# A change to a kernel

A Trainium2 kernel in raw Bass. Each change is traced through the code before it is run; then its result is given, and at the end why.

## The inputs

From the reference program:

~~~python
D_MODEL = 2048
BATCH = 1
SEQ = 256
DEPTH = 1
F32 = jnp.float32
CHUNK = 64
N_META = 16
N_MIXERS = 3
CONV_WIDTH = 31
MLA_HEADS = D_MODEL // 128
MLA_Q_LORA = D_MODEL // 4
MLA_KV_LORA = D_MODEL // 8
MLA_NOPE = 128
MLA_ROPE = 64
MLA_V = 128
ROPE_THETA = 10000.0
Q_BLOCK = 128
HGRN_HEAD_DIM = 128
HGRN_HEADS = D_MODEL // HGRN_HEAD_DIM
HGRN_BLOCK = 16
N_EXPERTS = 32
N_GROUPS = 4
EXPERTS_PER_GROUP = N_EXPERTS // N_GROUPS
TOP_K = 2
EXPERT_FF = D_MODEL // 4
MOE_BLOCK = 256
DEEPNORM_ALPHA = (2 * DEPTH) ** 0.25
DEEPNORM_BETA = (8 * DEPTH) ** -0.25
N_CONV_LAYERS = len(range(0, DEPTH, N_MIXERS))
N_MLA_LAYERS = len(range(1, DEPTH, N_MIXERS))
N_HGRN_LAYERS = len(range(2, DEPTH, N_MIXERS))
LN_EPS = 1e-5
RMS_EPS = 1e-6
kernel_name = 'hybrid_chunk_causal_conv_mla_hgrn2_moe'
~~~

The reference program's inputs, by name, type and shape:

~~~text
x: float32 [1, 256, 2048]
meta_tokens: float32 [16, 2048]
ln_mix_g: float32 [1, 2048]
ln_mix_b: float32 [1, 2048]
ln_ffn_g: float32 [1, 2048]
ln_ffn_b: float32 [1, 2048]
conv_pw1_w: float32 [1, 2048, 4096]
conv_pw1_b: float32 [1, 4096]
conv_dw_w: float32 [1, 31, 2048]
conv_dw_b: float32 [1, 2048]
conv_ln_g: float32 [1, 2048]
conv_ln_b: float32 [1, 2048]
conv_pw2_w: float32 [1, 2048, 2048]
conv_pw2_b: float32 [1, 2048]
mla_wdq: float32 [0, 2048, 512]
mla_q_norm_g: float32 [0, 512]
mla_wuq: float32 [0, 512, 3072]
mla_wdkv: float32 [0, 2048, 320]
mla_kv_norm_g: float32 [0, 256]
mla_wukv: float32 [0, 256, 4096]
mla_wo: float32 [0, 2048, 2048]
hgrn_w_in: float32 [0, 2048, 8192]
hgrn_lb_logits: float32 [1, 2048]
hgrn_norm_g: float32 [0, 128]
hgrn_wo: float32 [0, 2048, 2048]
router_w: float32 [2048, 32]
router_b: float32 [32]
moe_w_gate: float32 [1, 32, 2048, 512]
moe_w_up: float32 [1, 32, 2048, 512]
moe_w_down: float32 [1, 32, 512, 2048]
~~~

## The kernel

This version passes the check below. Parts that the changes do not touch are left out, as marked.

~~~python
import concourse.bass as bass
from concourse import mybir
from concourse.bass import ds
from contextlib import ExitStack
D = 2048
SEQ = 256
META = 16
LEN = META + SEQ
TAPS = 31
E = 32
GROUPS = 4
PER = E // GROUPS
FF = 512
P = 128
KT = D // P
TT = SEQ // P
SLOTS = 64
BLOCKS = SEQ // SLOTS
ALPHA = 2.0 ** 0.25
LN_EPS = 1e-5
PAD = TAPS - 1 - META
PAR = 5 + TAPS
# ... lines 23 to 25 left out
W1_CHUNKS = 2 * KT
W_CHUNKS = W1_CHUNKS + KT
QUAD = 4
QUADS = E // QUAD
PW2_LEAD = 2
MID_QUAD = 4
N_CONSTS = 9
# ... lines 33 to 38 stand in the diff
AFTER_LOGITS = 24
TERMS = 17
PAIR_OF = (0, 1, 2, 1)
# ... lines 42 to 48 stand in the diff
    f32r = mybir.dt.float32r
    ALU, ACT, AX = mybir.AluOpType, mybir.ActivationFunctionType, mybir.AxisListType
    ctx = ExitStack()
    with ctx:
        def sb(name, shape, dt=f32):
            return ctx.enter_context(nc.sbuf_tensor(name, shape, dt))
        def sem(name):
            return ctx.enter_context(nc.semaphore(name))
# ... lines 57 to 65 left out
        s_hi = xT_r[:, :, 0:SEQ]
        xT = ring_xT[:, RING * 2048:RING * 2048 + KT * LEN].rearrange("p (k t) -> p k t", t=LEN)
        squares = xT[:, :, 0:SEQ]
        hT = xT[:, :, 0:SEQ]
        s_lo = under("s_lo", [P, KT, SEQ])
        conv = sb("conv", [P, KT, SEQ])
# ... lines 72 to 76 left out
        h_lo_all = sb("h_lo_all", [P, 2, D])
        gain, bias = (conv[:, 8 * a:8 * a + 8, :].rearrange("p k t -> p (k t)") for a in range(2))
        gain_cols, bias_cols = sb("gain_cols", [P, KT]), sb("bias_cols", [P, KT])
        gain_k, bias_k = sb("gain_k", [P, KT]), sb("bias_k", [P, KT])
        row_sums = sb("row_sums", [P, 2, E])
        offset = sb("offset", [P, TT, E])
        par = sb("par", [P, KT * PAR])
        glu_sig = sb("glu_sig", [P, 2, LEN])
        u = sb("u", [P, 2, PAD + LEN])
        terms_r = under("terms_r", [P, TERMS, SEQ])
# ... lines 87 to 92 stand in the diff
        ident = sb("ident", [P, P])
        ident_alpha = sb("ident_alpha", [P, P])
        b2_cols = sb("b2_cols", [P, KT])
        b2_parts = sb("b2_parts", [P, 2, KT], f32r)
        ones_r = sb("ones_r", [P, P], f32r)
        before = sb("before", [P, P], bf16)
        ones_b = sb("ones_b", [P, P], bf16)
        rw = sb("rw", [P, KT * E])
        logit_parts = glu_sig[:, 0, 0:SEQ]
# ... lines 102 to 134 left out
        xgT = conv[:, :, :].rearrange("p k (i s) -> p k i s", i=QUAD)
# ... lines 136 to 140 left out
        midT = par[:, 0:256].rearrange("p (c s) -> p c s", c=2)
        result = ring[:, 0:TT, :]
        wd_end = wd.rearrange("e (f p) n -> e p f n", p=P)
        ps = ctx.enter_context(nc.psum_tensor("ps", [P, 8, 512], f32))
        def running(j):
            bank = 7 - j % 2
            return ps[:, bank, 0:SEQ], ps[:, bank, SEQ:2 * SEQ]
        def products_of(j):
            return terms[:, SUMMED * (j % 2):SUMMED * (j % 2) + SUMMED, :]
        ps_sums = ps[:, 0, SEQ:SEQ + 2 * E]
        ps_raw = ps[:, 6, 0:TT * E].rearrange("p (t e) -> p t e", t=TT)
        ps_score, ps_hot, ps_rank0 = (ps[:, 7, a * TT * E:(a + 1) * TT * E].rearrange("p (t e) -> p t e", t=TT)
                                      for a in range(3))
        small = 3 * TT * E
        gscore, gmark = (ps[:, 7, small + a * TT * GROUPS:small + (a + 1) * TT * GROUPS]
# ... lines 156 to 162 stand in the diff
        ROWS_BANK = (4, 6)
        ROWS_AT = (64, 96)
        ps_gu, ps_mid, ps_pT = ps[:, 0, :], ps[:, 1, 0:256], ps[:, 1, 256:512]
        ps_y, ps_x, ps_add = ps[:, 2:4, :], ps[:, 4:6, :], ps[:, 6:8, :]
        arrived = [sem(f"arrived{s}") for s in range(RING)]
        arrived_odd, arrived_h = sem("arrived_odd"), sem("arrived_h")
# ... lines 169 to 184 left out
        made = sem("made")
        begun = sem("begun")
        taps = sem("taps")
        pool_terms = sem("pool_terms")
        pooled = sem("pooled")
        sums = sem("sums")
        kept = sem("kept")
        ones_r_s = sem("ones_r_s")
        b2_hi, b2_lo, b2_rows_s = sem("b2_hi"), sem("b2_lo"), sem("b2_rows_in")
# ... lines 194 to 199 stand in the diff
        root_made = sem("root_made")
        pool_steps = sem("pool_steps")
        scaled = sem("scaled")
        silu_c = sem("silu_c")
        pw2 = sem("pw2")
# ... lines 205 to 245 left out
        def wait(eng, s, value):
            if isinstance(value, int) and value <= 0:
                return
            eng.wait_ge(s, value)
        w1_v = w1.rearrange("(p k) n -> p k n", k=KT)
        DVE_LOWS = (1,)
        def piece(c, q):
            size = KT // PIECES[c]
            return slice(q * size, (q + 1) * size)
        def by_rows(chunk):
            return chunk.rearrange("p (k n) -> p k n", k=KT)
        def first_rounded(eng, c, q):
            if q < PIECES[c] - 1:
                eng.wait_ge(w_first_hi[c], q + 1)
            else:
                eng.wait_ge(w_hi, c + 1)
        def low_made(eng, n):
            if isinstance(n, int) and n <= max(DVE_LOWS):
                if n in DVE_LOWS:
                    eng.wait_ge(w_lo_dve, DVE_LOWS.index(n) + 1)
                else:
                    eng.wait_ge(w_lo, n + 1 - sum(m < n for m in DVE_LOWS))
            else:
                eng.wait_ge(w_lo, n + 1 - len(DVE_LOWS))
# ... lines 270 to 278 left out
        LOADS = [("gate", 0, 0), ("up", 0, 2), ("gate", 1, 4), ("up", 1, 6), ("down", 0, 8), ("down", 1, 10)]
        def landed_before(s):
            return W_CHUNKS // RAW if s < RAW else 0
        def chunk_used(eng, s, items):
            if not (isinstance(items, int) and items <= 0):
# ... lines 284 to 289 stand in the diff
            return n_is(n, 1) or n_is(n, 2)
        def normed_in(k):
            return [a <= k < b for a, b in NORMED].index(True)
        def n_is_first(n):
            return isinstance(n, int) and n == 0
# ... lines 295 to 299 left out
        def load_quads(eng):
            eng.wait_ge(pairs_s, 1)
            return eng.value_load(quads_i[0:1, 0:1], min_val=QUADS, max_val=BLOCKS * QUADS)
        def load_last(eng):
            return eng.value_load(quads_i[0:1, 1:2], min_val=QUADS - 1, max_val=BLOCKS * QUADS - 1)
        def load_late(eng):
            return eng.value_load(quads_i[0:1, 3:4], min_val=MID_QUAD, max_val=(BLOCKS - 1) * QUADS + MID_QUAD)
        def load_late_adds(eng):
            return eng.value_load(quads_i[0:1, 4:5], min_val=16 * MID_QUAD - 8,
                                  max_val=16 * ((BLOCKS - 1) * QUADS + MID_QUAD) - 8)
        def load_last_adds(eng):
            return eng.value_load(quads_i[0:1, 2:3], min_val=16 * (QUADS - 1) - 8, max_val=16 * (BLOCKS * QUADS - 1) - 8)
        @block.sync
        def _(sp):
# ... lines 314 to 321 left out
            def pw1_chunks(i, xT_v=None):
                for c in range(8):
                    col = (c % 2) * D + (4 * i + c // 2) * P
                    if xT_v is not None and c < 2:
                        first_pieces(c, col, xT_v)
                        continue
# ... lines 328 to 331 left out
                    if xT_v is not None and c == 2:
                        sp.dma_start(par[:, :], par_in).then_inc(par_s, 16)
# ... lines 334 to 345 left out
            for dst, src in ((gain_k, ln1_g), (bias_k, ln1_b)):
                sp.dma_start(dst[:, :].rearrange("p (g c) -> p g c", g=2),
                             src.rearrange("o (g p c) -> p (o g) c", g=2, c=8)).then_inc(cols_s, 16)
# ... lines 349 to 356 left out
            sp.wait_ge(w_used, W1_CHUNKS)
# ... lines 358 to 378 left out
            def second_in_halves(e):
                for half in range(2):
# ... lines 381 to 384 left out
                    for w_v, slot in ((wg_v, 0), (wu_v, 2)):
                        src = w_v[ds(e, 1), 0, :, :].rearrange("o p n -> (o p) n")
                        sp.dma_start(ring[:, slot + half, :], src[:, half * 2048:(half + 1) * 2048]
                                     ).then_inc(arrived[slot + half], 16)
            def expert_chunks(n, e, q, after=None, own=False, ends=False):
# ... lines 390 to 396 left out
                for kind, a, s in LOADS:
# ... lines 398 to 410 left out
                    src = w_v[ds(e, 1), a, :, :].rearrange("o p n -> (o p) n")
# ... lines 412 to 428 left out
                    sp.dma_start(ring[:, s:s + 2, :].rearrange("p a n -> p (a n)"), src).then_inc(arrived[s], 16)
# ... lines 430 to 438 left out
            last = load_last(sp)
# ... lines 440 to 448 left out
            sp.wait_ge(freed[UP_END], QUAD * last + QUAD)
# ... lines 450 to 457 left out
        def _(pool):
            n_marks = [0]
            def mark(ins):
                n_marks[0] += 1
                ins.then_inc(marks, 1)
                pool.wait_ge(marks, n_marks[0])
            def const(ins):
                ins.then_inc(consts, 1)
# ... lines 466 to 487 left out
            def pool_sum(tile, j):
                part = products_of(j)
                last = isinstance(tile, int) and tile == KT - 1
# ... lines 491 to 494 left out
                nc.gpsimd.tensor_tensor(part[:, 0, :], part[:, 0, :], part[:, 1, :], ALU.add
                                        ).then_inc(pool_steps if last else pooled, 1)
# ... lines 497 to 508 left out
            def shift_tiles(a, b):
# ... lines 510 to 512 left out
                nc.gpsimd.tensor_tensor(part, part, shift.rearrange("p (o t) -> p o t", o=1)
                                        .broadcast_to([P, b - a, SEQ]), ALU.subtract).then_inc(centred, 1)
            def inverse_root(count, dst, var):
                pool.wait_ge(var_ready, count)
                nc.gpsimd.tensor_tensor(dst, var, minus_half[:, 0:dst.shape[1]], ALU.pow).then_inc(root_made, 1)
# ... lines 518 to 536 left out
            for n in range(W1_CHUNKS + 2, W_CHUNKS):
# ... lines 538 to 541 left out
            for n in range(4):
                t, g = n % 2, n // 2
                part = slice(8 * g, 8 * g + 8)
# ... lines 545 to 548 left out
            for n in range(4):
                t, g = n % 2, n // 2
                part = slice(8 * g, 8 * g + 8)
                nc.gpsimd.tensor_tensor(by_k(t, g), h_hi[:, t, part, :].bitcast(f32), h_lo[:, t, part, :].bitcast(f32),
                                        ALU.add).then_inc(h_sum, 1)
            inverse_root(1 + TT, rstd[:, :], mv[:, :, 1])
            pool.wait_ge(bias2_s, 16)
            for c in range(4):
                cols = slice(c * 512, (c + 1) * 512)
                pool.wait_ge(scaled_r, c + 1)
                nc.gpsimd.tensor_tensor(result[:, 1, cols], result[:, 1, cols], bias[:, cols], ALU.add
                                        ).then_inc(out_pool, 1)
        @block.scalar
        def _(act):
            def preload(func):
                act.preload_act_table(func)
            def high(n, c):
                act.wait_ge(arrived[raw_slot(c)], 16 * (n - c) // RAW + 16 * (c // RAW) + 16)
                wait(act, w_used, n - PARTS + 1)
                nc.scalar.activation(ring_r[:, hi_slot(c), :], ring[:, raw_slot(c), :], ACT.Copy
                                     ).then_inc(w_hi, 1)
            preload(ACT.Sigmoid)
            for c in range(2):
                for q in range(PIECES[c]):
                    ks, last = piece(c, q), q == PIECES[c] - 1
                    if c == 0:
                        act.wait_ge(xT_in_s[q], 16)
                        nc.scalar.activation(x_hi[:, ks, :], xT[:, ks, :], ACT.Copy).then_inc(x_hi_s, 1)
                    act.wait_ge(arrived[raw_slot(c)] if last else w_first_in[c][q], 16)
                    nc.scalar.activation(by_rows(ring_r[:, hi_slot(c), :])[:, ks, :],
                                         by_rows(ring[:, raw_slot(c), :])[:, ks, :], ACT.Copy
                                         ).then_inc(w_hi if last else w_first_hi[c], 1)
            for n in range(2, PARTS):
                high(n, n)
# ... lines 583 to 588 stand in the diff
                    last = isinstance(tile, int) and tile == KT - 1
                    at = tile * PAR
                    first = isinstance(tile, int) and tile == 0
                    def gate():
                        act.wait_ge(w_used, 2 * tile + 2)
                        wait(act, made, tile - 1)
                        nc.scalar.activation(glu_sig[:, j % 2, :], ps[:, 2 * PAIR_OF[j] + 1, 0:LEN], ACT.Sigmoid,
                                             bias=par[:, ds(at + 1, 1)]).then_inc(glu_s, 1)
                    if first:
                        gate()
                    elif isinstance(i, int) and j == 0:
                        gate()
# ... lines 601 to 607 stand in the diff
                    if not last and not first:
# ... lines 609 to 615 stand in the diff
                            ins = nc.scalar.activation(running(j)[m], u[:, j % 2, k:k + SEQ], ACT.Identity,
# ... lines 617 to 623 stand in the diff
                                                   scale=par[:, ds(at + 5 + k, 1)])
                    ins.then_inc(pool_terms, 1)
                    if first:
                        for m in range(2):
                            high(m + PARTS, m + PARTS)
                    if isinstance(tile, int) and 0 < tile <= SHIFT_TILES:
                        keep_before(i, j)
            def keep_before(i, j):
                tile = 4 * i + j - 1
                act.wait_ge(taps, tile * TILE_OPS + TILE_OPS)
                nc.scalar.activation(conv[:, ds(tile, 1), :].rearrange("p o t -> p (o t)"),
                                     running((j + 3) % 4)[1], ACT.Copy).then_inc(kept, 1)
            gates_of(0)
            act.wait_ge(consts, N_CONSTS)
            nc.scalar.activation(ones_r[:, :], ones[:, :], ACT.Copy).then_inc(ones_r_s, 1)
            gates_of(1)
# ... lines 640 to 655 stand in the diff
            nc.scalar.activation(newton, rstd_c, ACT.Square).then_inc(root_2, 1)
            nc.scalar.activation(minus_root, rstd_c, ACT.Copy, scale=-0.5).then_inc(root_2, 1)
            preload(ACT.Silu)
            for k in range(KT):
                if k == NORMED[-1][0]:
                    high(W1_CHUNKS + PARTS, PARTS)
                act.wait_ge(scaled, normed_in(k) + 1)
                nc.scalar.activation(conv[:, k, :], conv[:, k, :], ACT.Silu,
                                     scale=par[:, k * PAR + 3:k * PAR + 4],
                                     bias=par[:, k * PAR + 4:k * PAR + 5]).then_inc(silu_c, 1)
            act.wait_ge(cols_s, 64)
            for w, cols in enumerate((gain_k, bias_k)):
                nc.scalar.activation(ln_parts[:, w, 0, :], cols[:, :], ACT.Copy).then_inc(ln_hi, 1)
            for n in range(W1_CHUNKS + PARTS + 1, W_CHUNKS):
                high(n, n)
            preload(ACT.Sigmoid)
            for n in range(4, 4 * TT):
# ... lines 673 to 676 left out
                nc.scalar.activation(h[:, n // 4, n % 4 * 512:(n % 4 + 1) * 512], ps[:, n, :], ACT.Copy
                                     ).then_inc(raw_1, 1)
            for n in range(4):
                t, half = n // 2, n % 2
                act.wait_ge(hT_ps, n + 1)
                nc.scalar.activation(hT[:, 8 * half:8 * half + 8, t * P:(t + 1) * P],
                                     ps[:, 4 * t + 2 * half:4 * t + 2 * half + 2, :]
                                     .rearrange("p b (k c) -> p (b k) c", c=P), ACT.Copy).then_inc(hT_sb, 1)
            act.wait_ge(logits, 1)
            nc.scalar.activation(logit_parts[:, 0:P], ps[:, 0, 0:P], ACT.Copy).then_inc(logit_sb, 1)
            def high_rows(n):
                t, g = n % 2, n // 2
                act.wait_ge(normed, t + 1)
                nc.scalar.activation(h_hi[:, t, 8 * g:8 * g + 8, :], by_k(t, g), ACT.Copy).then_inc(h_hi_s, 1)
# ... lines 691 to 696 left out
            preload(ACT.Silu)
            def copy_x(i):
                chunk_used(act, UP_END, QUAD * i)
                for b in range(8):
                    act.wait_ge(x_ps, 8 * i + b + 1)
                    for k in (2 * b, 2 * b + 1):
                        ins = nc.scalar.activation(xgT[:, k, :, :].rearrange("p i s -> p (i s)"),
                                                   ps_x[:, b % 2, k % 2 * 256:(k % 2 + 1) * 256], ACT.Identity,
                                                   scale=gain_k[:, k:k + 1], bias=bias_k[:, k:k + 1])
                    ins.then_inc(x_sb, 1)
# ... lines 707 to 728 left out
            last = load_last(act)
# ... lines 730 to 737 left out
            act.wait_ge(add_ps, 16 * last + 8)
            for c in range(4):
# ... lines 740 to 742 left out
                if c == 1:
                    act.wait_ge(gain2_s, 16)
                    act.wait_ge(pT_sb, 2 * last + 2)
# ... lines 746 to 750 left out
            nc.scalar.activation(ps_gain[:, 2, :], gain[:, 2 * 512:3 * 512], ACT.Copy).then_inc(gain_ps, 1)
            act.wait_ge(rstd_2, 1)
            for c in range(4):
                act.wait_ge(centred_g, c + 1)
                part = result[:, 1, c * 512:(c + 1) * 512]
                nc.scalar.activation(part, part, ACT.Copy, scale=rstd[:, 1:2]).then_inc(scaled_r, 1)
        @block.vector
        def _(dve):
            n_step, n_root = [0], [0]
            def done(ins):
                n_step[0] += 1
                ins.then_inc(step, 1)
# ... lines 763 to 768 left out
            def refine(root, var, tmp, signal=None):
                done(nc.vector.tensor_tensor(tmp, root, root, ALU.mult))
                done(nc.vector.tensor_tensor(tmp, tmp, var, ALU.mult))
                done(nc.vector.tensor_scalar(tmp, tmp, -0.5, 1.5, ALU.mult, ALU.add))
                ins = nc.vector.tensor_tensor(root, root, tmp, ALU.mult)
                if signal is None:
                    done(ins)
                else:
                    ins.then_inc(signal, 1)
# ... lines 778 to 790 left out
            def make_u(tile):
                j = tile % 4
                dve.wait_ge(glu_s, tile + 1)
                nc.vector.scalar_tensor_tensor(
                    out=u[:, tile % 2, PAD:PAD + LEN], in0=ps[:, 2 * PAIR_OF[j], 0:LEN],
                    scalar=par[:, tile * PAR:tile * PAR + 1], in1=glu_sig[:, tile % 2, :],
                    op0=ALU.add, op1=ALU.mult).then_inc(made, 1)
            def conv_tile(tile):
# ... lines 799 to 808 stand in the diff
                                                   scalar=par[:, at + 5 + k:at + 6 + k], in1=dst,
                                                   op0=ALU.mult, op1=ALU.add).then_inc(taps, 1)
                if tile + 1 < KT:
# ... lines 812 to 822 stand in the diff
                if tile >= SHIFT_TILES:
                    dve.wait_ge(shifted, 1)
                    nc.vector.tensor_tensor(conv[:, tile, :], sums_ab[1], shift, ALU.subtract).then_inc(taps, 1)
                elif tile == 0:
                    nc.vector.tensor_copy(total_c, sums_ab[1]).then_inc(taps, 1)
                else:
                    nc.vector.tensor_tensor(total_c, sums_ab[1], total_c, ALU.add).then_inc(taps, 1)
# ... lines 830 to 832 left out
            def over_tiles(row, a, b):
                return row.rearrange("p (o t) -> p o t", o=1).broadcast_to([P, b - a, SEQ])
            def centre_tiles(c):
                a, b = NORMED[c]
                dve.wait_ge(centred, len(SHIFTED))
                part = conv[:, a:b, :]
                done(nc.vector.tensor_tensor(part, part, over_tiles(mean_sb, a, b), ALU.subtract))
            def scale_tiles(c):
                a, b = NORMED[c]
                part = conv[:, a:b, :]
                nc.vector.tensor_tensor(part, part, over_tiles(rstd_c, a, b), ALU.mult).then_inc(scaled, 1)
            def split_tiles(c):
                a, b = NORMED[c]
                dve.wait_ge(silu_c, b)
                nc.vector.tensor_copy(s_hi[:, a:b, :], conv[:, a:b, :]).then_inc(s_hi_s, 1)
                dve.wait_ge(s_hi_s, c + 1)
                nc.vector.tensor_tensor(s_lo[:, a:b, :], conv[:, a:b, :], s_hi[:, a:b, :].bitcast(f32),
                                        ALU.subtract).then_inc(s_lo_s, 1)
            dve.wait_ge(sums, 1)
            done(nc.vector.tensor_copy(mean_sb, ps_mean))
            done(nc.vector.tensor_tensor(newton, ps_mean, mean_sb, ALU.mult))
            dve.wait_ge(sums, 2)
            nc.vector.scalar_tensor_tensor(out=var_c, in0=ps_var, scalar=LN_EPS, in1=newton,
                                           op0=ALU.add, op1=ALU.subtract).then_inc(var_in, 1)
# ... lines 857 to 859 left out
            done(nc.vector.tensor_tensor(newton, newton, var_c, ALU.mult))
            dve.wait_ge(root_2, 2)
            done(nc.vector.scalar_tensor_tensor(out=rstd_c, in0=newton, scalar=-3.0, in1=minus_root,
                                                op0=ALU.add, op1=ALU.mult))
# ... lines 864 to 874 left out
            for cols, dst in ((bias_cols, bias_rw.rearrange("p (k e) -> p k e", e=E)), (gain_cols, rw_k)):
                nc.vector.tensor_tensor(dst, rw_k, cols[:, :].rearrange("p (k o) -> p k o", o=1)
                                        .broadcast_to([P, KT, E]), ALU.mult).then_inc(scaled_rw, 1)
            dve.wait_ge(scaled_rw, 2)
            for a, part in enumerate((bias_rw, rw[:, :])):
                nc.vector.tensor_reduce(row_sums[:, a, :], part.rearrange("p (k e) -> p e k", e=E), AX.X,
                                        ALU.add).then_inc(rows_sum_in, 1)
# ... lines 882 to 885 left out
            def norm_stats(t):
                for c in range(4 if t == 0 else 0):
                    cols = slice(c * 512, (c + 1) * 512)
                    dve.wait_ge(pw2, c + 1)
                    nc.vector.scalar_tensor_tensor(out=h[:, 0, cols], in0=h[:, 0, cols], scalar=ALPHA, in1=ps[:, c, :],
                                                   op0=ALU.mult, op1=ALU.add).then_inc(raw_0, 1)
                for c in range(4):
                    dve.wait_ge((raw_0, raw_1)[t], c + 1)
                    ins = nc.vector.bn_stats(stats[:, t, c, :], h[:, t, c * 512:(c + 1) * 512])
                done(ins)
                done(nc.vector.bn_aggr(mv[:, t, :], stats[:, t, :, :].rearrange("p c s -> p (c s)")))
                nc.vector.tensor_scalar(mv[:, t, 1:2], mv[:, t, 1:2], LN_EPS, None, ALU.add).then_inc(var_ready, 1)
# ... lines 898 to 902 left out
            def normalise(t):
                dve.wait_ge(hT_ps, 2 + 2 * t)
                nc.vector.tensor_scalar(h[:, t, :], h[:, t, :], mv[:, t, 0:1], rstd[:, t:t + 1],
                                        ALU.subtract, ALU.mult).then_inc(normed, 1)
# ... lines 907 to 920 left out
            for t in range(TT):
                ins = nc.vector.scalar_tensor_tensor(out=ps_raw[:, t, :], in0=ps_raw[:, t, :], scalar=rstd[:, t:t + 1],
                                                     in1=offset[:, t, :], op0=ALU.mult, op1=ALU.add)
            ins.then_inc(logit_sum, 1)
# ... lines 925 to 929 left out
            for t in range(TT):
                for g in range(GROUPS):
                    ins = nc.vector.max(top8[:, t, g, :], sel[:, t, g * PER:(g + 1) * PER])
# ... lines 933 to 943 left out
            for t in range(TT):
                ins = nc.vector.tensor_tensor(
# ... lines 946 to 954 left out
            for k in range(2):
                ins = nc.vector.tensor_tensor((ps_hot, hot[:, 1, :, :])[k], no_b,
# ... lines 957 to 980 left out
            for b in range(1, BLOCKS):
                ins = nc.vector.tensor_scalar(more[:, b:b + 1], most[:, :], float(b * SLOTS), float(QUADS),
# ... lines 983 to 991 left out
            for k in range(2):
                for t in range(TT):
                    nc.vector.tensor_tensor_reduce(out=picked[:, :], in0=score[:, t, :], in1=hot[:, k, t, :],
                                                   scale=1.0, scalar=0.0, op0=ALU.mult, op1=ALU.add,
# ... lines 996 to 1000 left out
            for k in range(2):
                ins = nc.vector.tensor_tensor(gates[:, k, :], gates[:, k, :], gsum[:, :], ALU.mult)
# ... lines 1003 to 1008 left out
            def add_rows(adds, banks, skip_last=False):
                for k in banks:
# ... lines 1011 to 1014 left out
                    nc.vector.tensor_tensor(part, part, ps_add[:, k % 2, :], ALU.add).then_inc(added, 1)
            def scale_rows(half):
# ... lines 1017 to 1021 left out
                nc.vector.scalar_tensor_tensor(out=part, in0=part, scalar=ALPHA, in1=gain_1,
                                               op0=ALU.mult, op1=ALU.mult).then_inc(total_0, 1)
                dve.wait_ge(total_0, 2 * half + 1)
                nc.vector.scalar_tensor_tensor(out=part, in0=bias_1, scalar=ALPHA, in1=part,
                                               op0=ALU.mult, op1=ALU.add).then_inc(total_0, 1)
                dve.wait_ge(total_0, 2 * half + 2)
            def quad(i, ends=False, adds=None):
# ... lines 1029 to 1032 left out
                nc.vector.tensor_tensor(
                    pick_w[:, :, :, :], pick[:, :, :, :].bitcast(f32),
                    weight[:, :, ds(expert_of(QUAD * i), QUAD)].rearrange("p t (i o) -> p t i o", o=1)
                    .broadcast_to([P, TT, QUAD, SLOTS]), ALU.mult).then_inc(weighted, 1)
                if not ends:
                    pick_slots(i + 1)
                for q in range(QUAD):
# ... lines 1040 to 1047 left out
                    nc.vector.tensor_tensor(mid, act_sb, ps_gu[:, up:up + 256], ALU.mult).then_inc(mid_done, 1)
# ... lines 1049 to 1077 left out
            last = load_last(dve)
# ... lines 1079 to 1092 left out
            def end_add(c):
# ... lines 1094 to 1099 left out
                for t in range(TT):
                    if c < 3:
                        dve.wait_ge(added, adds - 2 + 2 * c + t + 1)
                    ins = nc.vector.bn_stats(stats[:, t, c, :], h[:, t, cols] if c < 3 else ps_end[:, t, :])
# ... lines 1104 to 1112 left out
            for t in range(TT):
                ins = nc.vector.bn_aggr(mv[:, t, :], stats[:, t, :, :].rearrange("p c s -> p (c s)"))
            done(ins)
            nc.vector.tensor_scalar(mv[:, :, 1], mv[:, :, 1], LN_EPS, None, ALU.add).then_inc(var_ready, 1)
            def centre(t, c):
                cols = slice(c * 512, (c + 1) * 512)
                src, by = (h[:, t, cols], ps_gain[:, c, :]) if c < 3 else (ps_end[:, t, :], gain[:, cols])
# ... lines 1120 to 1133 left out
            for c in range(5):
                if c < 4:
                    centre(0, c).then_inc(centred_0, 1)
                if c > 0:
                    cols = slice((c - 1) * 512, c * 512)
                    dve.wait_ge(centred_0, c)
                    nc.vector.scalar_tensor_tensor(out=result[:, 0, cols], in0=ps[:, SCALED_BANK[c - 1], :],
                                                   scalar=rstd[:, 0:1], in1=bias[:, cols],
                                                   op0=ALU.mult, op1=ALU.add).then_inc(out_dve, 1)
        @block.tensor
        def _(pe):
# ... lines 1145 to 1159 left out
            def pw1_part(n, c, bank, part, ks):
# ... lines 1161 to 1166 left out
                for k in ks:
                    mm = nc.tensor.matmul(ps[:, bank, 0:LEN], w[:, k, :], x_part[:, k, :],
                                          start=(part == 0 and k == 0), stop=(part == 2 and k == KT - 1))
                return mm
            def shift_mean():
                pe.wait_ge(consts, N_CONSTS)
                pe.wait_ge(made, 3)
                pe.wait_ge(glu_s, 3)
                pe.wait_ge(taps, SHIFT_TILES * TILE_OPS)
                nc.tensor.matmul(ps_shift, mean_w[:, :], total_c, start=True, stop=True).then_inc(shift_ps, 1)
            def pw1_pass(i, begin=0, shift_at=None):
                for c in range(begin, 8):
# ... lines 1179 to 1184 left out
                    if c % 2 == 0:
                        wait(pe, made, 4 * before_i + before_j + 1)
# ... lines 1187 to 1192 left out
            for _ in range(WARM):
                nc.tensor.matmul(ps[:, 7, 0:P], ones[:, :], ones[:, :], start=True, stop=True)
            for q in range(PIECES[0]):
                for part in range(3):
                    mm = pw1_piece(0, q, part)
                if q < PIECES[0] - 1:
                    for _ in range(WARM_PIECE):
                        nc.tensor.matmul(ps[:, 7, 0:P], ones[:, :], ones[:, :], start=True, stop=True)
# ... lines 1201 to 1205 left out
            pw1_pass(1, shift_at=4)
            with pe.Fori(2, KT // 4) as i:
                pw1_pass(i)
            def prime_bias(bank):
                nc.tensor.matmul(ps[:, bank, :], ones_r[0:2, :], b2_rows[:, bank % 4 * 512:(bank % 4 + 1) * 512],
                                 start=True, stop=False)
# ... lines 1212 to 1245 stand in the diff
            for bank in (4, 5):
                prime_bias(bank)
                mm = prime_x(bank)
            mm.then_inc(primed, 1)
            def pw2_part(t, k):
                n = W1_CHUNKS + k
# ... lines 1252 to 1254 left out
                for at, (part, nb) in enumerate(order):
# ... lines 1256 to 1263 left out
                    if k == KT - 1 and part == 2 and at < len(order) - (1 if t == 1 else 0):
                        mm.then_inc(pw2, 1)
                return mm
            for step_k in range(KT + PW2_LEAD):
                if step_k < KT:
                    k = step_k
                    pe.wait_ge(s_hi_s, normed_in(k) + 1)
                    pe.wait_ge(w_hi, W1_CHUNKS + k + 1)
                    pw2_part(0, k)
                if step_k == KT:
                    pe.wait_ge(raw_0, 1)
                    pe.wait_ge(rows_sum_in, 2)
                    nc.tensor.matmul(ps_sums, ones[:, :], row_sums[:, :, :].rearrange("p a e -> p (a e)"),
# ... lines 1277 to 1280 left out
            def keep_clock(count):
                for _ in range(count):
                    mm = nc.tensor.matmul(ps[:, 3, 0:P], ones[:, :], ones[:, :], start=True, stop=True)
                return mm
            pe.wait_ge(sums_sb, 1)
            for t in range(TT):
                for k in range(KT):
                    if k % 4 == 0:
                        pe.wait_ge((raw_0, raw_1)[t], k // 4 + 1)
                    mm = nc.tensor.transpose(ps[:, 4 * t + k // 4, (k % 4) * P:(k % 4 + 1) * P],
                                             h[:, t, k * P:(k + 1) * P], ident[:, :])
# ... lines 1292 to 1335 left out
            def combine(rows, pairs, adds, banks):
                pe.wait_ge(y_sb[0], rows)
                pe.wait_ge(y_sb[1], rows)
# ... lines 1339 to 1344 left out
            def combine_last(rows, pairs, adds, banks):
                pe.wait_ge(y_sb[0], rows)
                pe.wait_ge(y_sb[1], rows)
                pe.wait_ge(pT_sb, pairs)
                for k in banks:
                    t, cb = k // 4, k % 4
                    if cb == 3:
                        dst = ps_end[:, t, :]
                    else:
                        dst = ps_add[:, k % 2, :]
# ... lines 1355 to 1385 left out
            def quad(i, ends=False, adds=None):
                if adds is None:
                    adds = 16 * i - 8 if not ends else last_adds
                for q in range(QUAD):
# ... lines 1390 to 1464 left out
                    for c in range(2):
                        src = mid[:, c * P:(c + 1) * P] if ends and q == QUAD - 1 else mid[:, c::2]
# ... lines 1467 to 1505 left out
            last = load_last(pe)
# ... lines 1507 to 1515 left out
def kernel(**inputs):
# ... lines 1517 to 1522 left out
    tiles = [inp["conv_pw1_b"][0][:D].reshape(KT, P), inp["conv_pw1_b"][0][D:].reshape(KT, P),
             inp["conv_dw_b"][0].reshape(KT, P), inp["conv_ln_g"][0].reshape(KT, P), inp["conv_ln_b"][0].reshape(KT, P)]
    tiles += [tap.reshape(KT, P) for tap in inp["conv_dw_w"][0]]
    par = np.stack(tiles, axis=0).transpose(2, 1, 0).reshape(P, KT * PAR)
# ... lines 1527 to 1541 left out
~~~

## The check

Each version is built for the chip and then run in the instruction-level simulator with its race detector on. The run must end, and the outputs must be finite and agree with the reference within bounds. A version can fail by a data race, a semaphore race, a deadlock, NaN or inf, wrong values, a read of memory that it has not written, or a refusal by the build. The simulator fills memory that was never written with NaN and refuses most reads of bytes that still belong to an earlier tile.

## Change 1, to the kernel above

~~~diff
--- before.py
+++ after.py
@@ -33,6 +33,8 @@
 BEGUN = 2
 SUMMED = 4
 DVE_TAPS = TAPS - BEGUN - SUMMED
+LAST_PE = 10
+LAST_DVE = TAPS - SUMMED - LAST_PE
 WARM = 16
 PIECES = (4, 2)
 WARM_PIECE = 2
@@ -42,7 +44,9 @@
 TILE_OPS = DVE_TAPS + 3
 SHIFT_TILES = 4
 SHIFTED = ((0, 4),)
-SQUARED = ((4, 8), (8, 12), (12, 14), (14, 15), (0, 4), (15, 16))
+SQUARED = ((4, 8), (8, 12), (12, 14), (0, 4), (14, 15), (15, 16))
+SQUARED_FIRST = 2
+QUARTER = 32
 NORMED = ((0, 1), (1, 2), (2, 4), (4, 8), (8, 12), (12, 16))
 def build(nc, xT_in, x_in, par_in, w1, w2, b2, ln1_g, ln1_b, ln2_g, ln2_b, rw_in, rb_in, wg, wu, wd, out):
     f32, bf16, u32, i32 = mybir.dt.float32, mybir.dt.bfloat16, mybir.dt.uint32, mybir.dt.int32
@@ -87,6 +91,8 @@
         terms = sb("terms", [P, TERMS, SEQ])
         mean_sb, rstd_c, var_c, newton = (terms[:, m, :] for m in range(TERMS - 4, TERMS))
         minus_root, total_c, shift = (terms[:, m, :] for m in range(TERMS - 7, TERMS - 4))
+        quarter_mean, quarter_sq = terms[:, 8, :], terms[:, 9, :]
+        diag = h_lo_all[:, 0, 256:256 + LAST_PE * P].rearrange("p (m c) -> p m c", c=P)
         minus_half = sb("minus_half", [P, TT])
         ones = sb("ones", [P, P])
         mean_w = sb("mean_w", [P, P])
@@ -156,7 +162,8 @@
                          .rearrange("p (t g) -> p t g", t=TT) for a in range(2))
         gfirst = ps[:, 7, small + 2 * TT * GROUPS:small + 2 * TT * GROUPS + TT]
         best_f = ps[:, 7, small + 32:small + 32 + 2 * TT].rearrange("p (t k) -> p t k", t=TT)
-        ps_shift, ps_mean, ps_var = ps[:, 5, 0:SEQ], ps[:, 5, 0:SEQ], ps[:, 4, 0:SEQ]
+        ps_shift, ps_mean, ps_var = ps[:, 5, 0:SEQ], ps[:, 5, 0:SEQ], ps[:, 4, SEQ:2 * SEQ]
+        ps_quarter_mean, ps_quarter_sq, ps_taps = ps[:, 5, 0:SEQ], ps[:, 4, 0:SEQ], ps[:, 2, 0:SEQ]
         ps_end = ps[:, 4:6, :]
         ps_gain = ps[:, 0:3, :]
         SCALED_BANK = (6, 7, 3, 4)
@@ -194,6 +201,8 @@
         shift_ps, shifted = sem("shift_ps"), sem("shifted")
         centred = sem("centred")
         squared = sem("squared")
+        diag_s, taps_ps = sem("diag_s"), sem("taps_ps")
+        quarters_ps, quarters_sb = sem("quarters_ps"), sem("quarters_sb")
         var_in = sem("var_in")
         root, root_2 = sem("root"), sem("root_2")
         var_ready = sem("var_ready")
@@ -284,6 +293,8 @@
                 eng.wait_ge(freed[s], items)
         def last_use(kind, s):
             return s // 4 * 4 + 3 if kind != "down" else s + 1
+        def conv_ready(eng, k):
+            eng.wait_ge(taps, k * TILE_OPS + (TILE_OPS if k < KT - 1 else LAST_DVE + 3))
         def n_is(n, value):
             return isinstance(n, int) and n == value
         def in_halves(n):
@@ -583,6 +594,13 @@
             act.wait_ge(b2_s, 16)
             nc.scalar.activation(b2_parts[:, 0, :], b2_cols[:, :], ACT.Copy).then_inc(b2_hi, 1)
             act.wait_ge(par_s, 16)
+            def square(c):
+                a, b = SQUARED[c]
+                if (a, b) in SHIFTED:
+                    act.wait_ge(centred, SHIFTED.index((a, b)) + 1)
+                else:
+                    conv_ready(act, b - 1)
+                nc.scalar.activation(squares[:, a:b, :], conv[:, a:b, :], ACT.Square).then_inc(squared, 1)
             def gates_of(i):
                 for j in range(4):
                     tile = 4 * i + j
@@ -601,7 +619,16 @@
                         high(2 * tile + PARTS, 2 * j + PARTS)
                     else:
                         high(2 * tile + PARTS, 2 * j + PARTS)
+                        if last:
+                            for m in range(LAST_PE):
+                                k = LAST_DVE + m
+                                ins = nc.scalar.activation(diag[:, m, :], ident[:, :], ACT.Copy,
+                                                           scale=par[:, at + 5 + k:at + 6 + k])
+                            ins.then_inc(diag_s, 1)
                         gate()
+                        if last:
+                            for c in range(SQUARED_FIRST):
+                                square(c)
                         if isinstance(i, int) and tile == SHIFT_TILES + 1:
                             act.wait_ge(shift_ps, 1)
                             nc.scalar.activation(shift, ps_shift, ACT.Copy, scale=KT / SHIFT_TILES).then_inc(shifted, 1)
@@ -609,7 +636,7 @@
                         high(2 * tile + 1 + PARTS, 2 * j + 1 + PARTS)
                     act.wait_ge(made, tile + 1)
                     wait(act, taps, (tile - 1) * TILE_OPS)
-                    for m in range(BEGUN):
+                    for m in range(0 if last else BEGUN):
                         k = DVE_TAPS + m
                         tap = par[:, ds(at + 5 + k, 1)]
                         if m == 0:
@@ -617,7 +644,8 @@
                                                        scale=tap, bias=par[:, ds(at + 2, 1)])
                         else:
                             ins = nc.scalar.activation(running(j)[m], u[:, j % 2, k:k + SEQ], ACT.Copy, scale=tap)
-                    ins.then_inc(begun, 1)
+                    if not last:
+                        ins.then_inc(begun, 1)
                     for m in range(SUMMED):
                         k = DVE_TAPS + BEGUN + m
                         ins = nc.scalar.activation(products_of(j)[:, m, :], u[:, j % 2, k:k + SEQ], ACT.Copy,
@@ -640,16 +668,15 @@
             with act.Fori(2, KT // 4 - 1) as i:
                 gates_of(i)
             gates_of(KT // 4 - 1)
-            for c, (a, b) in enumerate(SQUARED):
-                if (a, b) in SHIFTED:
-                    act.wait_ge(centred, SHIFTED.index((a, b)) + 1)
-                else:
-                    act.wait_ge(taps, (b - 1) * TILE_OPS + DVE_TAPS + (3 if b < KT else 2))
-                nc.scalar.activation(squares[:, a:b, :], conv[:, a:b, :], ACT.Square).then_inc(squared, 1)
-                if c == 2:
-                    high(W1_CHUNKS + 3, 3)
-                if c == len(SQUARED) - 2:
-                    preload(ACT.Abs_reciprocal_sqrt)
+            for c in range(SQUARED_FIRST, len(SQUARED) - 1):
+                square(c)
+            act.wait_ge(quarters_ps, 1)
+            nc.scalar.activation(quarter_mean, ps_quarter_mean, ACT.Copy, scale=1.0 / QUARTER).then_inc(quarters_sb, 1)
+            high(W1_CHUNKS + 3, 3)
+            act.wait_ge(quarters_ps, 2)
+            nc.scalar.activation(quarter_sq, ps_quarter_sq, ACT.Copy, scale=1.0 / QUARTER).then_inc(quarters_sb, 1)
+            square(len(SQUARED) - 1)
+            preload(ACT.Abs_reciprocal_sqrt)
             act.wait_ge(var_in, 1)
             nc.scalar.activation(rstd_c, var_c, ACT.Abs_reciprocal_sqrt).then_inc(root, 1)
             act.wait_ge(root, 1)
@@ -799,10 +826,18 @@
                 at = tile * PAR
                 count = tile * TILE_OPS
                 sums_ab = running(tile % 4)
+                last = tile == KT - 1
+                n_taps = LAST_DVE if last else DVE_TAPS
                 dve.wait_ge(made, tile + 1)
-                dve.wait_ge(begun, tile + 1)
-                for k in range(DVE_TAPS):
+                if not last:
+                    dve.wait_ge(begun, tile + 1)
+                for k in range(n_taps):
                     dst = sums_ab[k % 2]
+                    if last and k < 2:
+                        nc.vector.tensor_scalar(dst, u[:, tile % 2, k:k + SEQ], par[:, at + 5 + k:at + 6 + k],
+                                                par[:, at + 2:at + 3] if k == 0 else 0.0, ALU.mult, ALU.add
+                                                ).then_inc(taps, 1)
+                        continue
                     if k > 1:
                         dve.wait_ge(taps, count + k - 1)
                     nc.vector.scalar_tensor_tensor(out=dst, in0=u[:, tile % 2, k:k + SEQ],
@@ -812,11 +847,14 @@
                     make_u(tile + 1)
                 rest = products_of(tile)[:, 0, :]
                 dve.wait_ge(pooled, tile + 1)
-                dve.wait_ge(taps, count + DVE_TAPS)
+                dve.wait_ge(taps, count + n_taps)
                 nc.vector.tensor_tensor(rest, sums_ab[0], rest, ALU.add).then_inc(taps, 1)
-                dve.wait_ge(taps, count + DVE_TAPS + 1)
-                if tile == KT - 1:
-                    nc.vector.tensor_tensor(conv[:, tile, :], sums_ab[1], rest, ALU.add).then_inc(taps, 1)
+                dve.wait_ge(taps, count + n_taps + 1)
+                if last:
+                    nc.vector.tensor_tensor(rest, sums_ab[1], rest, ALU.add).then_inc(taps, 1)
+                    dve.wait_ge(taps, count + n_taps + 2)
+                    dve.wait_ge(taps_ps, 1)
+                    nc.vector.tensor_tensor(conv[:, tile, :], ps_taps, rest, ALU.add).then_inc(taps, 1)
                     return
                 nc.vector.tensor_tensor(sums_ab[1], sums_ab[1], rest, ALU.add).then_inc(taps, 1)
                 dve.wait_ge(taps, count + DVE_TAPS + 2)
@@ -1212,34 +1250,48 @@
             def prime_x(bank):
                 return nc.tensor.matmul(ps[:, bank, :], ident_alpha[:, :],
                                         h[:, bank // 4, bank % 4 * 512:(bank % 4 + 1) * 512], start=False, stop=False)
-            def squares_part(c):
-                pe.wait_ge(squared, c + 1)
-                for k in range(*SQUARED[c]):
-                    mm = nc.tensor.matmul(ps_var, mean_w[:, :], squares[:, k, :], start=(k == SQUARED[0][0]),
-                                          stop=(k == KT - 1))
+            def quarter_sum(dst, src, tiles):
+                for at, k in enumerate(tiles):
+                    rows = slice(QUARTER * (at % 4), QUARTER * (at % 4) + QUARTER)
+                    mm = nc.tensor.matmul(dst[rows, :], ones[:, 0:QUARTER], src[:, k, :], start=(at < 4),
+                                          stop=(at >= len(tiles) - 4))
                 return mm
-            def mean_part(k):
-                pe.wait_ge(taps, k * TILE_OPS + DVE_TAPS + (3 if k < KT - 1 else 2))
-                return nc.tensor.matmul(ps_mean, mean_w[:, :], conv[:, k, :], start=(k == SHIFT_TILES),
-                                        stop=(k == KT - 1))
+            def last_taps():
+                pe.wait_ge(made, KT)
+                pe.wait_ge(diag_s, 1)
+                for m in range(LAST_PE):
+                    k = LAST_DVE + m
+                    mm = nc.tensor.matmul(ps_taps, diag[:, m, :], u[:, (KT - 1) % 2, k:k + SEQ], start=(m == 0),
+                                          stop=(m == LAST_PE - 1))
+                mm.then_inc(taps_ps, 1)
+            def fold(dst, src, start=False, stop=False):
+                return nc.tensor.matmul(dst, mean_w[:, :], src, start=start, stop=stop)
             pe.wait_ge(consts, N_CONSTS)
             pe.wait_ge(made, KT - 1)
             pe.wait_ge(b2_rows_s, 32)
             pe.wait_ge(ones_r_s, 1)
+            conv_ready(pe, KT - 3)
+            quarter_sum(ps_quarter_mean, conv, range(SHIFT_TILES, KT - 2)).then_inc(quarters_ps, 1)
             for bank in range(2):
                 prime_bias(bank)
-            for k in range(SHIFT_TILES, KT - 1):
-                mean_part(k)
-            pe.wait_ge(made, KT)
-            for bank in range(2, 4):
-                prime_bias(bank)
-            for c in range(5):
-                squares_part(c)
+            last_taps()
+            prime_bias(3)
+            pe.wait_ge(squared, len(SQUARED) - 1)
+            quarter_sum(ps_quarter_sq, squares, range(KT - 1)).then_inc(quarters_ps, 1)
             pe.wait_ge(x_s, 16)
             prime_bias(7)
             prime_x(7)
-            mean_part(KT - 1).then_inc(sums, 1)
-            squares_part(5).then_inc(sums, 1)
+            pe.wait_ge(quarters_sb, 1)
+            fold(ps_mean, quarter_mean, start=True)
+            conv_ready(pe, KT - 2)
+            fold(ps_mean, conv[:, KT - 2, :])
+            pe.wait_ge(quarters_sb, 2)
+            fold(ps_var, quarter_sq, start=True)
+            conv_ready(pe, KT - 1)
+            fold(ps_mean, conv[:, KT - 1, :], stop=True).then_inc(sums, 1)
+            pe.wait_ge(squared, len(SQUARED))
+            fold(ps_var, squares[:, KT - 1, :], stop=True).then_inc(sums, 1)
+            prime_bias(2)
             prime_bias(6)
             prime_x(6)
             pe.wait_ge(var_in, 1)
~~~

### Trace

1. The diff, hunk by hunk.
 - Constants: LAST_PE=10, LAST_DVE=31-4-10=17. SQUARED puts (0,4) fourth; SQUARED_FIRST=2, QUARTER=32.
 - Buffers: quarter_mean and quarter_sq are terms rows 8 and 9; diag is h_lo_all[:, 0, 256:1536].
 - PSUM: ps_var moves to bank 4 columns 256:512. ps_quarter_sq is bank 4 0:256, ps_quarter_mean bank 5, ps_taps bank 2.
 - Semaphores: diag_s, taps_ps, quarters_ps, quarters_sb. Helper conv_ready on taps.
 - ScalarE: square(c), diag writes, no begun writes for tile 15, two early squares, quarter copies.
 - VectorE: tile 15 has 17 taps, the first two by tensor_scalar, and adds ps_taps.
 - TensorE: quarter_sum, last_taps, fold, and a new order of primes.

2. Tap coverage of tile 15. VectorE does k=0..16. TensorE does `k = LAST_DVE + m`, 17..26. ScalarE products use `DVE_TAPS + BEGUN + m` = 27..30. All 31 appear once. The bias par[at+2], formerly in ScalarE's m=0 term, now enters as scalar2 at k==0. u has 14+272=286 columns; TensorE's last slice is 26..282, inside.

3. Counts on taps. TILE_OPS=28. Tile 15 increments 17+1+1+1=20, and conv_ready asks 15*28+20=440. For k<15 it asks 28(k+1), the old value. Inner waits: k=2 waits count+1 (op 0 done), k=16 waits count+15 (op 14 done), then count+17, +18, +19, each reachable. The old final total was 447; every printed wait on it has been converted. Left-out lines cannot be checked for another.

4. Does dropping the begun wait expose sums_ab? running(15) is bank 6, last used by tile 13. In tile 14 VectorE waits taps up to 14*28+27, which implies all of tile 13's operations, reads of bank 6 included. ScalarE no longer writes bank 6 for tile 15. Its keep_before reads belong to early tiles. Closed. begun ends at 15, and the printed waits on it for tile 15 are skipped.

5. tensor_scalar writes fp32 into PSUM from SBUF u, with a pointer scalar and either a pointer or the immediate 0.0. Both pointers are fp32, so legal. `nc.vector.tensor_tensor(conv[:, tile, :], ps_taps, rest, ALU.add)` has one PSUM tensor input, also legal.

6. diag. `isinstance` makes last true only in gates_of(3), j=3, which takes the else branch containing the diag loop. ident is covered by ScalarE's `act.wait_ge(consts, N_CONSTS)` before gates_of(1). The last of ten writes increments diag_s, and ScalarE's queue is FIFO. TensorE waits diag_s>=1 and made>=16. Is h_lo_all in use then? The printed h_lo uses come after hT, long after taps_ps. The aliases between lines 72 and 140 are left out, so this cannot be settled further. diag[m] is ident scaled per partition, so the matmul gives tap[p]*u[p].

7. Bank 2. PAIR_OF[3]=1, so tile 15's pw1 output is in banks 2 and 3. make_u(15) reads bank 2, the gate reads bank 3. TensorE waits made>=16 before last_taps, which covers the VectorE read and, through glu_s, the ScalarE read; prime_bias(3) follows safely. prime_bias(2) is moved after conv_ready(pe, 15), so VectorE's read of ps_taps is finished. No collision.

8. Bank 5. Tile 14 used banks 4 and 5. `pe.wait_ge(made, KT - 1)` means 15 made, so both were read. quarter_sum takes tiles 4..13 after taps>=392. at=0..3 start the four quadrants; at=6..9 stop quadrants 2,3,0,1. Per the Trainium skill's PSUM page, first_mm clears a bank by the quadrants written, so four quadrant groups in one bank do not disturb each other. Is an output at partition 96 with M=32 legal? The TensorE page gives column tiles at 0/32/64/96, matched by the start partition. fold(ps_mean, start) waits quarters_sb>=1, so ScalarE has finished reading bank 5.

9. Bank 4. quarter_sum over squares 0..14: stops at 11..14, quadrants 3,0,1,2. It follows squared>=5. fold into columns 256:512 with start clears bits of the bank, but the quarter group is complete and copied (quarters_sb>=2). VectorE reads bank 4 only after sums=2, bank 5 after sums=1 while TensorE is on bank 4. After that TensorE goes to bank 2 and 6, then waits var_in before banks 4 and 5. Closed.

10. Bank 7. prime_bias(7) comes after squared>=5, whose square (14,15) waited for taps 420, tile 14 finished. Bank 6 is primed after 440. Both are safe.

11. Arithmetic. Each quadrant holds 32 equal rows of its sum. Copy with 1/32, then mean_w over 128 rows gives the sum of the four quadrants times mean_w. Tiles 14 and 15 are folded directly for the mean, tile 15 for squares. Tiles 0..3 contribute zero to the mean after the shift, as formerly. Tile 15's shift subtraction is not in the printed VectorE lines before or after; the new sum still includes rest, so it carries whatever rest carried.

12. Early squares overwrite xT. Could a pw1 matmul still read it? gate() at tile 15 waits w_used>=32, all pw1 chunks. square(0) waits taps 224, square(1) 336. Those depend on ScalarE work of tiles 7 and 11, already issued. No cycle.

13. Waiting cycle at the end. TensorE: taps 392, quarters_ps 1, made 16, diag_s, taps_ps, squared 5, quarters_ps 2, quarters_sb 1, taps 420, quarters_sb 2, taps 440, squared 6. ScalarE: squares 2,3,4 (taps 392, centred, taps 420), quarters_ps 1, the high copy, quarters_ps 2, square 5 on taps 440. VectorE needs taps_ps, issued before TensorE waits squared. The high copy waits w_used at 36-PARTS, as before the change, and PE had advanced no pw2 chunk then either. All resolve in order.

14. terms rows 8 and 9 lie between products (0..7) and minus_root (10); both are written on 128 partitions before the folds read them.

15. Forecast: the printed lines show every new access ordered. The riskiest is diag inside h_lo_all, ordered for its reader by `pe.wait_ge(diag_s, 1)`; next is the bank 2 reuse, closed by made>=16 and conv_ready. A pass is expected, with residual doubt in the left-out aliases.

Verdict before the run: it passes the check (chance of passing: 79 in 100).

### Result

The version passed the check. It also gave the right result on a Trainium2 chip.

## Why change 1 passed

A near version failed with a data race:

~~~text
PsumBankConflict: PSUM bank conflict (core 0): Activation READ(ps) and the earlier PE WRITE(ps) both use PSUM bank 5, partitions 0-31, and nothing orders them: the earlier instruction is PE instruction #1581 and engine Activation is only synchronized with PE instructions through #1569.
Prior Instruction I-5203 :  PE Matmult out=[dt.float32@ps_set+2816:[[4096, 128], [1, 256]]] in=[dt.float32@u_set+312:[[572, 128], [1, 256]], dt.float32@h_lo_all_set+1408:[[4096, 128], [1, 128]]] start_tensor_calc=False stop_tensor_calc=True tile_size=(128, 128) tile_position=(0, 0)  update:S[taps_ps]++1
[cut]
~~~

From that version to this one:

~~~diff
--- before.py
+++ after.py
@@ -164,5 +164,5 @@
         best_f = ps[:, 7, small + 32:small + 32 + 2 * TT].rearrange("p (t k) -> p t k", t=TT)
         ps_shift, ps_mean, ps_var = ps[:, 5, 0:SEQ], ps[:, 5, 0:SEQ], ps[:, 4, SEQ:2 * SEQ]
-        ps_quarter_mean, ps_quarter_sq, ps_taps = ps[:, 5, 0:SEQ], ps[:, 4, 0:SEQ], ps[:, 5, SEQ:2 * SEQ]
+        ps_quarter_mean, ps_quarter_sq, ps_taps = ps[:, 5, 0:SEQ], ps[:, 4, 0:SEQ], ps[:, 2, 0:SEQ]
         ps_end = ps[:, 4:6, :]
         ps_gain = ps[:, 0:3, :]
@@ -1276,6 +1276,5 @@
                 prime_bias(bank)
             last_taps()
-            for bank in range(2, 4):
-                prime_bias(bank)
+            prime_bias(3)
             pe.wait_ge(squared, len(SQUARED) - 1)
             quarter_sum(ps_quarter_sq, squares, range(KT - 1)).then_inc(quarters_ps, 1)
@@ -1293,4 +1292,5 @@
             pe.wait_ge(squared, len(SQUARED))
             fold(ps_var, squares[:, KT - 1, :], stop=True).then_inc(sums, 1)
+            prime_bias(2)
             prime_bias(6)
             prime_x(6)
~~~

ScalarE copies `ps_quarter_mean` out of bank 5 once `quarters_ps` reaches 1, while TensorE keeps issuing. The version holds because TensorE writes nothing to bank 5 in that window. It primes banks 0 and 1, runs `last_taps()` into `ps[:, 2, 0:SEQ]`, primes bank 3, sums into bank 4 and primes bank 7. Only after `pe.wait_ge(quarters_sb, 1)` does `fold(ps_mean, quarter_mean, start=True)` touch bank 5.

The near version put `ps_taps` at `ps[:, 5, SEQ:2 * SEQ]`. The message's PE write at ps+2816 (5*512+256) increments `taps_ps`, so it is the last of the ten tap matmuls. Two primes and ten taps make twelve instructions, the gap from #1569, likely the one carrying `quarters_ps`, to #1581. The message prints no ScalarE instruction; its bank 5 read is likely the quarter-mean copy. Disjoint columns do not help: the message and the Trainium skill's PSUM page both make a collision a matter of bank and partitions.

Moving the taps to bank 2 adds two needs. `pe.wait_ge(made, KT)` covers the last reads of banks 2 and 3. `prime_bias(2)` now follows `conv_ready(pe, KT - 1)`, so VectorE has read `ps_taps` before its `start=True` write.

The trace in hindsight. The forecast was right. Steps 7 and 8 decided it: bank 2 is free after `made` 16, its prime waits for taps 440, and the fold into bank 5 waits for `quarters_sb`. Neither asked outright what TensorE writes between `quarters_ps` 1 and `quarters_sb` 1, which is where the near version broke; step 13's order supplies the pieces. The counts hold on recount: 20 increments for tile 15, waits at 392, 420 and 440, the old total 447, and quadrant stops at 6..9 and 11..14. Steps 6 and 11 rested on left-out lines: the aliases of `h_lo_all`, and tile 15's shift. The result settles both as harmless for this check and for the chip run.

To carry over. When a change lets ScalarE evacuate a PSUM bank while TensorE runs on, list every TensorE write between the signal and the wait on the evacuation, and compare banks and partitions rather than columns. When a result moves to another bank, check that the bank's next `start=True` write comes after its reader.
